# A change to a kernel

A Trainium2 kernel in raw Bass. Each change is traced through the code before it is run; then its result is given, and at the end why.

## The inputs

From the reference program:

~~~python
D_MODEL = 1024
BATCH = 1
SEQ = 512
DEPTH = 1
CHUNK = 64
EPS = 1e-6
D_RNN = 1024
RNN_BLOCKS = 8
RNN_BW = D_RNN // RNN_BLOCKS
CONV_W = 4
RG_C = 8.0
GLA_HEADS = 4
GLA_DK = 128
GLA_DV = 256
GLA_RANK = 16
GLA_TAU = 16.0
N_EXPERTS = 128
TOP_K = 8
D_EXPERT = 256
D_SHARED = 256
ROUTED_SCALE = 2.5
MOE_BLOCK = 64
IN_SPLITS = (D_RNN, D_RNN, GLA_HEADS * GLA_DK, GLA_HEADS * GLA_DK, GLA_HEADS * GLA_DV, GLA_HEADS * GLA_DV, GLA_RANK, D_MODEL, D_MODEL)
N_IN = 2 * D_RNN + 2 * GLA_HEADS * GLA_DK + 2 * GLA_HEADS * GLA_DV + GLA_RANK + 2 * D_MODEL
kernel_name = 'hybrid_rglru_gla_moe_adaln_encoder'
_drawn_inputs = setup_inputs
def setup_inputs(seed: int = 0) -> dict:
    key = jax.random.key(seed)
    ks = jax.random.split(key, 32)
    L, D = DEPTH, D_MODEL
    def nrm(k, shape, scale):
        return jax.random.normal(k, shape, jnp.float32) * scale
    def gain(k, shape):
        return 1.0 + 0.02 * jax.random.normal(k, shape, jnp.float32)
    a_pow = jax.random.uniform(ks[12], (L, D_RNN), jnp.float32, minval=0.9, maxval=0.999)
    a0 = a_pow ** (1.0 / RG_C)
    rg_lambda = jnp.log(a0) - jnp.log1p(-a0)
    return {
        'x': nrm(ks[0], (BATCH, SEQ, D), 1.0),
        'c': nrm(ks[1], (BATCH, D), 1.0),
        'ada_w': nrm(ks[2], (L, D, 6 * D), 0.5 * D ** -0.5),
        'ada_b': nrm(ks[3], (L, 6 * D), 0.02),
        'norm1_g': gain(ks[4], (L, D)),
        'w_in': nrm(ks[5], (L, D, N_IN), D ** -0.5),
        'conv_w': nrm(ks[6], (L, CONV_W, D_RNN), CONV_W ** -0.5),
        'conv_b': nrm(ks[7], (L, D_RNN), 0.02),
        'rg_wa': nrm(ks[8], (L, RNN_BLOCKS, RNN_BW, RNN_BW), RNN_BW ** -0.5),
        'rg_ba': nrm(ks[9], (L, D_RNN), 0.02),
        'rg_wx': nrm(ks[10], (L, RNN_BLOCKS, RNN_BW, RNN_BW), RNN_BW ** -0.5),
        'rg_bx': nrm(ks[11], (L, D_RNN), 0.02),
        'rg_lambda': rg_lambda,
        'gla_w_up': nrm(ks[13], (L, GLA_RANK, GLA_HEADS * GLA_DK), GLA_RANK ** -0.5),
        'gla_b_up': nrm(ks[14], (L, GLA_HEADS * GLA_DK), 0.02),
        'gla_norm_g': gain(ks[15], (L, GLA_HEADS, GLA_DV)),
        'w_branch_a': nrm(ks[16], (L, D_RNN, D), D_RNN ** -0.5),
        'w_branch_b': nrm(ks[17], (L, GLA_HEADS * GLA_DV, D), (GLA_HEADS * GLA_DV) ** -0.5),
        'w_out': nrm(ks[18], (L, D, D), D ** -0.5),
        'norm2_g': gain(ks[19], (L, D)),
        'router_w': nrm(ks[20], (L, D, N_EXPERTS), D ** -0.5),
        'router_b': nrm(ks[21], (L, N_EXPERTS), 0.01),
        'exp_w_gu': nrm(ks[22], (L, N_EXPERTS, D, 2 * D_EXPERT), D ** -0.5),
        'exp_w_down': nrm(ks[23], (L, N_EXPERTS, D_EXPERT, D), D_EXPERT ** -0.5),
        'shared_w_gu': nrm(ks[24], (L, D, 2 * D_SHARED), D ** -0.5),
        'shared_w_down': nrm(ks[25], (L, D_SHARED, D), D_SHARED ** -0.5),
        'final_g': gain(ks[26], (D,)),
    }
def setup_inputs(seed=0):
    import zlib
    import numpy as np
    out = dict(_drawn_inputs(seed))
    spreads = {}
    factors = {'norm1_g': 3.348,
     'rg_ba': 49.061,
     'rg_bx': 37.958,
     'gla_b_up': 7.915,
     'gla_norm_g': 22.325,
     'final_g': 7.63,
     'conv_b': 4.903,
     'norm2_g': 6.638,
     'router_b': 4.176}
    for name, (base, spread) in spreads.items():
        noise = np.random.default_rng([zlib.crc32(name.encode()), seed]).standard_normal(out[name].shape)
        drawn = base * np.exp(spread * noise) if base else spread * noise
        out[name] = __import__('jax').numpy.asarray(drawn.astype(out[name].dtype))
    for name, factor in factors.items():
        out[name] = (out[name] * factor).astype(out[name].dtype)
    return out
~~~

## The kernel

This version passes the check below. Parts that the changes do not touch are left out, as marked.

~~~python
from contextlib import ExitStack
import concourse.bass as bass
from concourse import mybir
ALU = mybir.AluOpType
ACT = mybir.ActivationFunctionType
F32 = mybir.dt.float32
F32R = mybir.dt.float32r
BF16 = mybir.dt.bfloat16
U32 = mybir.dt.uint32
AX_X = mybir.AxisListType.X
P = 128
T = 512
TT = T // P
D = 1024
KT = D // P
NC = 512
CHUNK = 64
NCHUNK = T // CHUNK
HEADS = 4
DK = 128
DV = 256
# ... lines 22 to 24 left out
RG_C = 8.0
EPS = 1e-6
# ... lines 27 to 40 stand in the diff
W_RX, W_RG, W_Q, W_K, W_V, W_OG, W_LR, W_GA, W_GB = 0, 1024, 2048, 2560, 3072, 4096, 5120, 5136, 6160
ADA_AFTER = {("yb", 0): (4, 5), ("ga", 0): (6,), ("ya", 0): (7,), ("ga", 1): (8, 9), ("out", 0): (10, 11)}
PIECES = 4
PK = KT // PIECES
# ... lines 45 to 86 left out
def layer_program(nc, x, c, ada_w, ada_b, norm1_g, w_in, conv_w, conv_b, rg_wa, rg_ba, rg_wx, rg_bx,
# ... lines 88 to 90 left out
    J = {name: n for n, (name, _) in enumerate(jobs)}
    emptied_by = [engine for _, engine in jobs]
    emptied_n = [emptied_by[:n + 1].count(emptied_by[n]) for n in range(len(jobs))]
    with ExitStack() as ctx:
        def sb(name, shape, dt=F32, where=ctx):
            return where.enter_context(nc.sbuf_tensor(name, shape, dt))
        def sem(name):
            return ctx.enter_context(nc.semaphore(name))
        psum = ctx.enter_context(nc.psum_tensor("psum", [P, BANKS, NC], F32))
# ... lines 100 to 106 left out
        iota_row = sb("iota_row", [P, P])
        block_start = sb("block_start", [P, TABLE])
# ... lines 109 to 111 left out
        rstd = sb("rstd", [P, 8])
        mods = sb("mods", [P, 8, NC])
# ... lines 114 to 124 stand in the diff
        scale_w = sb("scale_w", [P, 2, KT, NC], F32, scale_place)
        scale_place.close()
        w_hi = sb("w_hi", [P, SPLITS, PK, NC], F32R, mix)
        w_lo = sb("w_lo", [P, SPLITS, PK, NC], F32R, mix)
# ... lines 129 to 163 left out
        later = sb("later", [P, P], F32, mix)
        in_chunk = sb("in_chunk", [P, 2], F32, mix)
        state = tmp_tok[:, :, :].rearrange("p s (h v) -> p s h v", h=HEADS)
# ... lines 167 to 192 stand in the diff
        sel = sb("sel", [P, TT, E], F32, moe)
        slot = sb("slot", [P, TT, E], F32, moe)
        mask = sb("mask", [P, TT, E], F32, moe)
# ... lines 196 to 215 stand in the diff
        xg_more = router[:].rearrange("p k e -> p (k e)"), mods[:, 0:2].rearrange("p a n -> p (a n)")
# ... lines 217 to 227 stand in the diff
        dve_emptied = sem("dve_emptied")
        act_own = sem("act_own")
# ... lines 230 to 273 left out
        u2_out = [sem(f"u2_out{s}") for s in range(2)]
        fg_in = sem("fg_in")
# ... lines 276 to 284 left out
        rel_ready = sem("rel_ready")
        pick_ready = sem("pick_ready")
        idx_psum = sem("idx_psum")
        idx_ready = sem("idx_ready")
# ... lines 289 to 301 stand in the diff
        hT_ready = sem("hT_ready")
        y_psum = sem("y_psum")
# ... lines 304 to 310 stand in the diff
        w_ready = sem("w_ready")
# ... lines 312 to 314 left out
        slots_in = [[sem(f"slots_in{t}_{g}") for g in range(SUM_GROUPS)] for t in range(TT)]
# ... lines 316 to 318 left out
        def bank(name):
            return psum[:, J[name] % BANKS, :]
        def wait_job(eng, name):
            eng.wait_ge(job_done, J[name] + 1)
        def wait_emptied(eng, name):
            n = J[name]
            eng.wait_ge(act_emptied if emptied_by[n] == "act" else dve_emptied, emptied_n[n])
# ... lines 326 to 331 left out
            def settle(self):
                self.eng.wait_ge(self.s, self.n)
# ... lines 334 to 348 left out
        S = {name: n for n, name in enumerate(split_names)}
# ... lines 350 to 359 left out
        def split_hi(act, name, pieces=range(PIECES)):
# ... lines 361 to 370 left out
        def split_lo(dve, name, pieces=range(PIECES)):
            for p in pieces:
                at = place_of(name, p)
                dve.wait_ge(hi_ready, PIECES * S[name] + p + 1)
                dve.tensor_tensor(w_lo[:, at], raw(p), w_hi[:, at].bitcast(F32), ALU.subtract).then_inc(pieces_done, 1)
        expert_gu = exp_w_gu[0].rearrange("e (p k) f -> e p k f", k=KT)
        expert_dn = exp_w_down[0].rearrange("e (p j) n -> e p j n", j=2)
        slot_rows = [slot_dram[t * TILE_SLOTS:t * TILE_SLOTS + P * TOP_K].rearrange("(p r) d -> p r d", r=TOP_K) for t in range(TT)]
# ... lines 379 to 387 stand in the diff
        IDX = J["table"] % BANKS
        X0, GU, HT, Y0 = [(IDX + n) % BANKS for n in BANK_STEPS]
        moe_bank = lambda n: psum[:, n, :]
        def live_blocks(eng, ask=True):
            live_n = eng.value_load(live_count[0:1, 0:1], min_val=1, max_val=MOE_BLOCKS)
            with eng.Fori(0, SPANS) as span:
                with eng.If(live_n > span * (SPAN * UNROLL)):
                    with eng.Fori(0, SPAN) as group:
                        i = span * SPAN + group
                        for s in range(UNROLL):
                            b = i * UNROLL + s
                            if not ask:
                                yield i, s, b
                                continue
                            with eng.If(live_n > b):
                                yield i, s, b
                    eng.nop()
        block = ctx.enter_context(nc.Block())
        @block.sync
        def _(sp):
# ... lines 408 to 422 left out
            for n, (name, src) in enumerate(chunks):
                for p in range(PIECES):
                    if n:
                        sp.wait_ge(pieces_done, PIECES * (n - 1) + p + 1)
                    else:
# ... lines 428 to 474 stand in the diff
                if t == 3:
# ... lines 476 to 483 left out
        def _(pool):
            count = Own(pool, pool_own)
            def own(ins):
                count(ins)
                count.settle()
# ... lines 489 to 500 left out
            own(pool.affine_select(ident[:], ident[:], [[-1, P]], ALU.not_equal, 1.0, base=0, channel_multiplier=1))
            own(pool.affine_select(later[:], later[:], [[-1, P]], ALU.is_gt, 0.0, base=0, channel_multiplier=1))
            own(pool.affine_select(tri[:], tri[:], [[1, P]], ALU.is_gt, 0.0, base=0, channel_multiplier=-1))
            own(pool.memset(in_chunk[0:CHUNK, 0:1], 1.0))
            own(pool.memset(in_chunk[CHUNK:P, 1:2], 1.0))
            own(pool.iota(iota_row[:], [[1, P]], base=1, channel_multiplier=0, allow_small_or_imprecise_dtypes=True))
            own(pool.iota(block_start[:], [[P, TABLE]], base=0, channel_multiplier=0, allow_small_or_imprecise_dtypes=True))
            own(pool.memset(later[CHUNK:P, 0:CHUNK], 0.0))
            pool.nop().then_inc(consts_ready, 1)
            pool.wait_ge(row_sum, 3)
            pool.memset(wlr_lo.bitcast(F32), 0.0).then_inc(lr_zero, 1)
            wait_job(pool, ("out", 1, TT - 1))
            pool.memset(xg[:], 0.0).then_inc(xg_zero, 1)
            own(pool.iota(tok_cols[:, :, 0:1], [[0, TT], [0, 1]], base=0, channel_multiplier=1, allow_small_or_imprecise_dtypes=True))
            own(pool.iota(tok_cols[:, :, 1:2], [[P, TT], [0, 1]], base=-NO_ROW, channel_multiplier=0, allow_small_or_imprecise_dtypes=True))
            pool.nop().then_inc(xg_zero, 1)
# ... lines 517 to 535 left out
            def step(n):
                if not isinstance(n, int) or n > 0:
                    pool.wait_ge(step_done, n)
                pool.tensor_tensor(step_word[:], ones[0:1, 0:1], ones[0:1, 0:1], ALU.mult).then_inc(step_done, 1)
            def gather(n, s, at):
                pool.wait_ge(idx_ready, n + 1)
                step(at)
                pool.indirect_dma_start(rows_of(s), None, u2_dram, bass.IndirectOffsetOnAxis(row_idx[:, s], 0),
                                        bounds_check=T - 1, oob_is_err=False).then_inc(gathered[s], 16)
# ... lines 545 to 553 stand in the diff
                pool.indirect_dma_start(slot_dram, bass.IndirectOffsetOnAxis(add_idx[:, s % 2], 0), y_rows[:, s % 2], None,
                                        bounds_check=TT * TILE_SLOTS - 1, oob_is_err=False).then_inc(scattered[s % 2], 16)
        @block.scalar
        def _(act):
# ... lines 558 to 757 left out
            keep_turned(2)
# ... lines 759 to 814 stand in the diff
                act.activation(y_rows[:, s % 2], psum[:, Y0:Y0 + 2, :].rearrange("p g n -> p (g n)"), ACT.Copy, scale=row_w[:, s % 2:s % 2 + 1]).then_inc(y_ready, 1)
            for t in range(TT):
                act.wait_ge(h2_res, t + 1)
                act.activation(tmp_tok[:, 0], x_tok[:, t], ACT.Square, accum_out=stat[:, t:t + 1]).then_inc(sums3, 1)
                act.wait_ge(sums3, t + 1)
                act.activation(rstd[:, t:t + 1], stat[:, t:t + 1], ACT.Sqrt, bias=eps[:], scale=1.0 / D).then_inc(roots3, 1)
        @block.vector
        def _(dve):
# ... lines 823 to 1114 left out
            def shared_up(j):
                wait_job(dve, ("sgu", 2 * j + 1))
                wait_emptied(dve, ("sgu", 2 * j))
                tt(shT[:, j], sgate[:, j], bank(("sgu", 2 * j + 1)), ALU.mult).then_inc(dve_emptied, 1)
# ... lines 1119 to 1124 left out
            own.settle()
            ts(w_sum[:], w_sum[:], ROUTED_SCALE, None, ALU.mult).then_inc(w_part, 1)
# ... lines 1127 to 1135 stand in the diff
            dve.tensor_copy(slot[:].rearrange("p t e -> p (t e)"), bank("pos")).then_inc(dve_emptied, 1)
# ... lines 1137 to 1242 stand in the diff
                stt(row_w[:, s % 2:s % 2 + 1], got[:, s, 2:3], got[:, s, 3:4], got[:, s, 4:5], ALU.add, ALU.add).then_inc(w_ready, 1)
                dve.wait_ge(scattered[s % 2], (2 * i + s // 2) * 16 + 16)
                stt(add_idx[:, s % 2], row_idx[:, s], float(TOP_K), got[:, s, 5:6], ALU.mult, ALU.add).then_inc(add_ready, 1)
# ... lines 1246 to 1256 stand in the diff
                own.settle()
                stt(x_tok[:, t], x_tok[:, t], rstd[:, t:t + 1], row_a[:], ALU.mult, ALU.mult).then_inc(out_ready, 1)
            dve.wait_ge(fg_in, 16)
            for t in range(TT):
                rows = slots_of(t)
# ... lines 1262 to 1279 left out
        def _(pe):
# ... lines 1281 to 1439 left out
            def shared_product(t, ks):
                at = (t // 2 + 2 * (t % 2)) * P
                if ks[0] == 0:
# ... lines 1443 to 1450 stand in the diff
                wait_emptied(pe, ("u2T", t, 1))
                for k in range(KT):
                    mm = pe.matmul(bank("router")[:, t * E:(t + 1) * E], u2T[:, k, t * P:(t + 1) * P], router[:, k], start=(k == 0), stop=(k == KT - 1))
# ... lines 1454 to 1471 left out
            for t in range(TT):
                for i in range(t + 1):
                    mm = pe.matmul(bank("pos")[:, t * E:(t + 1) * E], tri[:] if i == t else ones_b[:], mask_b[:, i], start=(i == 0), stop=(i == t))
# ... lines 1475 to 1478 left out
            product("bstart_row", lambda k: nb_rep[:], lambda k: tri[:], dst=bank("bstart_row")[:, 0:E], tiles=1)
            shared_product(0, range(6, KT - 1))
            pe.wait_ge(over_ready, 1)
            product("table", lambda k: ones_b[:, 0:1], lambda k: over[:], dst=bank("table")[0:1, 0:TABLE], tiles=1)
# ... lines 1483 to 1493 stand in the diff
                if not isinstance(n, int) or n:
                    pe.wait_ge(xT_ready, n)
# ... lines 1496 to 1513 stand in the diff
            shared_product(2, range(3))
            find(1)
# ... lines 1516 to 1519 left out
            wait_emptied(pe, "bstart_row")
            turn_rows(0, 0, 16)
            shared_product(3, range(7))
# ... lines 1523 to 1549 stand in the diff
            pe.wait_ge(xT_ready, live_n + 2)
            pe.wait_ge(idx_ready, live_n + AHEAD)
            pe.wait_ge(h_ready, live_n + 1)
            pe.wait_ge(dve_emptied, emptied_by.count("dve"))
# ... lines 1554 to 1572 left out
def kernel(**inputs):
# ... lines 1574 to 1579 left out
    for name in _INS:
        a = _np.ascontiguousarray(inputs[name])
        arrays[f"in_{name}"] = a
        args.append(nc.dram_tensor(f"in_{name}", a.shape, _mybir.dt.from_np(a.dtype), kind="ExternalInput").ap())
# ... lines 1584 to 1587 left out
~~~

## The check

Each version is built for the chip and then run in the instruction-level simulator with its race detector on. The run must end, and the outputs must be finite and agree with the reference within bounds. A version can fail by a data race, a semaphore race, a deadlock, NaN or inf, wrong values, a read of memory that it has not written, or a refusal by the build. The simulator fills memory that was never written with NaN and refuses most reads of bytes that still belong to an earlier tile. The race detector takes semaphore waits and drains, with what follows from them, as order. Queue order serves between TensorE's matmuls and transposes, except in the row-tile case below; on another engine it does not order a compute instruction's write after an earlier compute instruction's read, whatever the distance. It also counts as data races, when nothing orders them, two engines on one PSUM bank and 32-partition quadrant, reads included; two matmuls from different row tiles of one tiling mode into one bank and quadrant; and two Pool instructions in which different Q7 cores both read or both write the same 16 partitions, the cores being counted from each operand's start partition. A wait on an engine's compute instruction covers its earlier compute instructions. Most reads of SBUF or PSUM bytes last written under another tensor's name are refused, padding included.

## Change 1, to the kernel above

~~~diff
--- before.py
+++ after.py
@@ -27,14 +27,19 @@
 E = 128
 TOP_K = 8
 DE = 256
-MOE_BLOCKS = (T * TOP_K - E) // P + E
+STREAMS = 2
+W = P // STREAMS
+PARTS = (T * TOP_K - E) // W + E
+MOE_BLOCKS = -(-PARTS // STREAMS)
 UNROLL, SPAN = 4, 4
 SPANS = -(-MOE_BLOCKS // (UNROLL * SPAN))
 AHEAD = 4
+STEPS = SPANS * SPAN * UNROLL + 2 * UNROLL
+STAGES = 3
 BANK_STEPS = 5, 7, 1, 2
 TILE_SLOTS = P * TOP_K + TOP_K
 NO_ROW = 2 * T
-TABLE = SPANS * SPAN * UNROLL + 2 * UNROLL
+TABLE = STREAMS * STEPS
 SUM_GROUPS = 4
 ROUTED_SCALE = 2.5
 BANKS = 8
@@ -114,11 +119,8 @@
         g2_row = mods[:, 6:8, :].rearrange("p a b -> p (a b)")
         row_a = sb("row_a", [P, D])
         tmp_tok = sb("tmp_tok", [P, 2, D])
-        ring_place = ExitStack()
-        ring = sb("ring", [P, 2, KT, NC], F32, ring_place)
-        ring_place.close()
-        gu_hi = sb("gu_hi", [P, 2, KT, 2 * DE], F32R)
         mix = ExitStack()
+        ring = sb("ring", [P, 2, KT, NC], F32, mix)
         uT_hi = sb("uT_hi", [P, KT, T], F32R, mix)
         uT_lo = sb("uT_lo", [P, KT, T], F32R, mix)
         scale_place = ExitStack()
@@ -167,26 +169,23 @@
         CW, CB, BA, BX, LAM, GN, AB, N1, CC = 0, 32, 40, 48, 56, 64, 72, 88, 96
         mix.close()
         moe = ExitStack()
-        lo_place = ExitStack()
-        slots_b = sb("slots_b", [P, TOP_K, D], F32, lo_place)
-        lo_place.close()
-        gu_lo = sb("gu_lo", [P, 2, KT, 2 * DE], F32R, moe)
-        raw_second = slots_b[:, TOP_K // 2:].rearrange("p k (a n) -> p (k a) n", a=2)
-        raw_place = ExitStack()
-        slots_c = sb("slots_c", [P, TOP_K, D], F32, raw_place)
-        raw_place.close()
-        gu_raw = sb("gu_raw", [P, KT, 2 * DE], F32, moe)
-        w_dn = sb("w_dn", [P, 3, 2, D], F32, moe)
+        slots_place = ExitStack()
+        slots = sb("slots", [P, 3, TOP_K, D], F32, slots_place)
+        slots_place.close()
+        stage = sb("stage", [P, STAGES, 6, D], F32, moe)
+        w_now = sb("w_now", [P, STREAMS, 6, D], F32, moe)
+        gu_part = lambda q, k: w_now[:, q, k // 2, (k % 2) * NC:(k % 2 + 1) * NC]
+        dn_part = lambda q, j, g: w_now[:, q, 4 + j, g * NC:(g + 1) * NC]
         u2T = ring[:, 1]
-        sgu_w = w_dn[:, 1:3].rearrange("p o j (a n) -> p (o j a) n", a=2)
-        xT_hi = sb("xT_hi", [P, 2, KT, P], F32R, moe)
-        xT_lo = sb("xT_lo", [P, 2, KT, P], F32R, moe)
+        sgu_w = ring[:, 0]
+        xT = sb("xT", [P, 2, KT, P], F32, moe)
+        square = xT[:, 0].rearrange("p k n -> p (k n)")
+        w_left = xT[:, 1, 0:TT]
         xg = sb("xg", [P, 2, D], F32, moe)
+        sdown_w = xg
         y_rows = tmp_tok
-        w_left = slots_b[:, TOP_K // 2, 0:TT * E].rearrange("p (t e) -> p t e", t=TT)
-        shT = sb("shT", [P, 2, T], F32, moe)
-        sdown_w = sb("sdown_w", [P, 2, D], F32, moe)
-        square = sdown_w[:, 0]
+        shT = mods[:, 4:6]
+        rows = sb("rows", [P, D], F32, moe)
         router = sb("router", [P, KT, E], F32, moe)
         bias_row = sb("bias_row", [P, E], F32, moe)
         scores = sb("scores", [P, TT, E], F32, moe)
@@ -196,20 +195,19 @@
         mask_b = sb("mask_b", [P, TT, E], BF16, moe)
         top8 = sb("top8", [P, TT, TOP_K], F32, moe)
         w3 = sb("w3", [P, 4, TT, E], BF16, moe)
-        n_col = sb("n_col", [P, 8], F32, moe)
+        n_col = sb("n_col", [P, 16], F32, moe)
         nb_rep = sb("nb_rep", [P, P], BF16, moe)
         over = sb("over", [P, TABLE], BF16, moe)
-        expert_of = mods[0:1, 2, 0:TABLE].bitcast(U32)
-        live_of = mods[0:1, 3, 0:TABLE].bitcast(U32)
+        step_expert = mods[0:1, 2, 0:TABLE].bitcast(U32)
+        step_load = mods[0:1, 2, 256:256 + TABLE].bitcast(U32)
+        step_loads = mods[0:1, 3, 0:TABLE].bitcast(U32)
         pick = scores[:, 0:2].bitcast(BF16).rearrange("p a (b n) -> p (a b) n", b=2)
-        pick_cols = sb("pick_cols", [P, TT, 6], BF16, moe)
+        pick_cols = sb("pick_cols", [P, TT, STREAMS, 6], BF16, moe)
         tok_cols = sb("tok_cols", [P, TT, 2], F32, moe)
         w_sum = sb("w_sum", [P, TT], F32, moe)
         got = sb("got", [P, UNROLL, 8], F32, moe)
-        rel = sb("rel", [P, TT, 1], F32, moe)
+        rel = sb("rel", [P, TT, STREAMS], F32, moe)
         row_idx = sb("row_idx", [P, UNROLL, 1], U32, moe)
-        order_of = mods[0:1, 4, 0:TABLE].bitcast(U32)
-        fresh_of = mods[0:1, 5, 0:TABLE].bitcast(U32)
         add_idx = sb("add_idx", [P, 2, 1], U32, moe)
         live_count = sb("live_count", [1, 1], U32, moe)
         row_w = sb("row_w", [P, 2], F32, moe)
@@ -217,11 +215,12 @@
         gate_h = sel[:, 0:2].rearrange("p a n -> p (a n)")
         h_tok = sel[:, 2:4].rearrange("p a n -> p (a n)")
         hT = mask[:, 0:2]
-        live_row = square[0:1, 0:TABLE]
-        expert_row = square[0:1, 256:512]
-        fresh_row = square[0:1, 512:768]
-        sgate = sdown_w[:, 1].rearrange("p (j n) -> p j n", j=2)
-        slots_a = ring[:].rearrange("p r (s a) n -> p (r s) (a n)", a=2)
+        live_row = rows[0:1, 0:TABLE]
+        expert_row = rows[0:1, 256:256 + TABLE]
+        fresh_row = rows[0:1, 512:512 + TABLE]
+        turn_row = rows[0:1, 768:768 + TABLE]
+        by_step = lambda row, q: row[:, 0:TABLE].rearrange("o (n q) -> o q n", q=STREAMS)[:, q]
+        sgate = tmp_tok[:, 0].rearrange("p (j n) -> p j n", j=2)
         moe.close()
         job_done = sem("job_done")
         act_emptied = sem("act_emptied")
@@ -289,13 +288,13 @@
         gathered = [sem(f"gathered{s}") for s in range(UNROLL)]
         xT_psum = sem("xT_psum")
         xT_ready = sem("xT_ready")
-        xT_hi_ready = sem("xT_hi_ready")
-        gu_in = [sem(f"gu_in{p}") for p in range(PIECES)]
-        second_in = [sem(f"second_in{p}") for p in range(PIECES)]
-        gu_hi_ready = sem("gu_hi_ready")
-        gu_split = sem("gu_split")
-        w_loaded = [sem(f"w_loaded{s}") for s in range(UNROLL)]
-        gu_done = sem("gu_done")
+        first_gu = [[sem(f"first_gu{q}_{g}") for g in range(2)] for q in range(STREAMS)]
+        first_dn = [sem(f"first_dn{q}") for q in range(STREAMS)]
+        gu_in = [sem(f"gu_in{g}") for g in range(2)]
+        dn_in = sem("dn_in")
+        gu_moved = [sem(f"gu_moved{g}") for g in range(2)]
+        dn_moved = sem("dn_moved")
+        gu_used = sem("gu_used")
         silu_done = sem("silu_done")
         h_ready = sem("h_ready")
         hT_psum = sem("hT_psum")
@@ -304,7 +303,6 @@
         y_ready = sem("y_ready")
         scattered = [sem(f"scattered{s}") for s in range(2)]
         found = sem("found")
-        sgu_used = sem("sgu_used")
         w_part = sem("w_part")
         w_done = sem("w_done")
         first_ready = sem("first_ready")
@@ -379,9 +377,9 @@
         def rows_of(s):
             return (xg[:, 0], xg[:, 1], *xg_more)[s % UNROLL]
         def slots_of(t):
-            return (slots_a, slots_b, slots_c)[t % 3]
-        def gu_of(w, order, p):
-            return w[:, bass.ds(order % 2, 1), PK * p:PK * p + PK].rearrange("p o k f -> p (o k) f")
+            return slots[:, t % 3]
+        def staged(load, first, n):
+            return stage[:, bass.ds((load + 1) % STAGES, 1), first:first + n].rearrange("p o a n -> p (o a) n")
         x_rows = x[0].rearrange("(t p) d -> p t d", p=P)
         SMALL = 1 + 2 * TT
         VECS = 9
@@ -428,47 +426,46 @@
                         sp.wait_ge(row_sum, 1)
                     sp.dma_start(raw(p), src[:, PK * p:PK * p + PK]).then_inc(piece_in[p], 16)
             sp.wait_ge(pieces_done, PIECES * len(chunks))
-            wait_job(sp, ("out", 1, TT - 1))
             sp.dma_start(sgu_w, k_major(shared_w_gu[0])).then_inc(shared_in[0], 16)
             wait_emptied(sp, ("out", 1, TT - 1))
-            def load_piece(e, p, to=gu_raw, landed=gu_in):
-                sp.dma_start(to[:, PK * p:PK * p + PK], expert_gu[bass.ds(e, 1), :, PK * p:PK * p + PK].rearrange("o p k f -> p (o k) f")).then_inc(landed[p], 16)
+            def gu_half(e, g):
+                return expert_gu[bass.ds(e, 1), :, 4 * g:4 * g + 4].rearrange("o p k f -> p (o k f)")
+            def dn_whole(e):
+                return expert_dn[bass.ds(e, 1)].rearrange("o p j n -> p (o j n)")
             sp.wait_ge(first_ready, 1)
-            first = sp.value_load(expert_of[0:1, 0:1], min_val=0, max_val=E - 1)
-            for p in range(PIECES):
-                load_piece(first, p)
-            sp.dma_start(w_dn[:, 0], expert_dn[bass.ds(first, 1)].rearrange("o p j n -> p (o j) n")).then_inc(w_loaded[0], 16)
+            experts = []
+            for q in range(STREAMS):
+                if q == 1:
+                    sp.wait_ge(first_ready, 2)
+                experts.append(sp.value_load(step_expert[0:1, q:q + 1], min_val=0, max_val=E - 1))
+                for g in range(2):
+                    sp.dma_start(w_now[:, q, 2 * g:2 * g + 2].rearrange("p a n -> p (a n)"), gu_half(experts[q], g)).then_inc(first_gu[q][g], 16)
+            for q in range(STREAMS):
+                sp.dma_start(w_now[:, q, 4:6].rearrange("p a n -> p (a n)"), dn_whole(experts[q])).then_inc(first_dn[q], 16)
+            for g in range(2):
+                sp.nop().then_inc(gu_in[g], 16)
+            sp.nop().then_inc(dn_in, 16)
             sp.wait_ge(tables_ready, 1)
-            def load_gu(b):
-                fresh = sp.value_load(fresh_of[0:1, bass.ds(b, 1)], min_val=0, max_val=1)
-                with sp.If(fresh > 0):
-                    e = sp.value_load(expert_of[0:1, bass.ds(b, 1)], min_val=0, max_val=E - 1)
-                    order = sp.value_load(order_of[0:1, bass.ds(b, 1)], min_val=0, max_val=E)
-                    for p in range(PIECES):
-                        sp.wait_ge(gu_split, order * PIECES + p + 1)
-                        load_piece(e, p)
-            def load_down(b, s):
-                with sp.If(live_n > b):
-                    e = sp.value_load(expert_of[0:1, bass.ds(b, 1)], min_val=0, max_val=E - 1)
-                    fresh = sp.value_load(fresh_of[0:1, bass.ds(b, 1)], min_val=0, max_val=1)
-                    order = sp.value_load(order_of[0:1, bass.ds(b, 1)], min_val=0, max_val=E)
-                    sp.wait_ge(y_psum, b + 1)
-                    sp.dma_start(w_dn[:, bass.ds(order % 3, 1)].rearrange("p o j n -> p (o j) n"), expert_dn[bass.ds(e, 1)].rearrange("o p j n -> p (o j) n"),
-                                 cond=fresh > 0, bounds_check="skip_entire_dma").then_inc(w_loaded[s], 16)
-            fresh = sp.value_load(fresh_of[0:1, 1:2], min_val=0, max_val=1)
-            with sp.If(fresh > 0):
-                second = sp.value_load(expert_of[0:1, 1:2], min_val=0, max_val=E - 1)
-                for p in range(PIECES):
-                    load_piece(second, p, raw_second, second_in)
+            def load(n, q):
+                turn = sp.value_load(step_load[0:1, bass.ds(STREAMS * n + q, 1)], min_val=0, max_val=TABLE)
+                with sp.If(turn > 0):
+                    e = sp.value_load(step_expert[0:1, bass.ds(STREAMS * n + q, 1)], min_val=0, max_val=E - 1)
+                    for g in range(2):
+                        sp.wait_ge(gu_in[g], turn * 16)
+                        sp.wait_ge(gu_moved[g], turn)
+                        sp.dma_start(staged(turn, 2 * g, 2).rearrange("p a n -> p (a n)"), gu_half(e, g)).then_inc(gu_in[g], 16)
+                    sp.wait_ge(dn_in, turn * 16)
+                    sp.wait_ge(dn_moved, turn)
+                    sp.dma_start(staged(turn, 4, 2).rearrange("p a n -> p (a n)"), dn_whole(e)).then_inc(dn_in, 16)
+            for i, s, b in live_blocks(sp, ask=False):
+                for q in range(STREAMS):
+                    load(b + 1, q)
             live_n = sp.value_load(live_count[0:1, 0:1], min_val=1, max_val=MOE_BLOCKS)
-            load_gu(2)
-            wait_job(sp, ("sgu", TT - 1))
-            load_down(1, 1)
-            for i, s, b in live_blocks(sp, ask=False):
-                load_gu(b + 3)
-                load_down(b + 2, (s + 2) % UNROLL)
+            sp.wait_ge(xT_psum, live_n + 2)
+            for s in range(UNROLL):
+                sp.wait_ge(gathered[s], (live_n + AHEAD - 1 - s) // UNROLL * 16 + 16)
+            sp.dma_start(row_a[:], final_g.rearrange("(o d) -> o d", o=1).broadcast_to([P, D])).then_inc(fg_in, 16)
             sp.dma_start(sdown_w[:], shared_w_down[0].rearrange("(j p) n -> p j n", p=P)).then_inc(shared_in[1], 16)
-            live_n = sp.value_load(live_count[0:1, 0:1], min_val=1, max_val=MOE_BLOCKS)
             sp.wait_ge(scattered[0], (live_n + 1) // 2 * 16 + 16)
             sp.wait_ge(scattered[1], live_n // 2 * 16 + 16)
             for t in range(TT):
@@ -545,9 +542,17 @@
             for n in range(AHEAD):
                 gather(n, n, n)
             pool.wait_ge(tables_ready, 1)
+            def move_down(n):
+                pool.wait_ge(y_psum, n + 3)
+                for q in range(STREAMS):
+                    turn = pool.value_load(step_load[0:1, bass.ds(STREAMS * n + q, 1)], min_val=0, max_val=TABLE)
+                    with pool.If(turn > 0):
+                        pool.wait_ge(dn_in, turn * 16 + 16)
+                        pool.tensor_copy(w_now[:, q, 4:6], staged(turn, 4, 2)).then_inc(dn_moved, 1)
             for i, s, b in live_blocks(pool):
                 pool.wait_ge(xT_psum, b + 1)
                 gather(b + AHEAD, s, 2 * b + AHEAD)
+                move_down(b + 1)
                 pool.wait_ge(y_ready, b + 3)
                 pool.wait_ge(add_ready, b + 1)
                 step(2 * b + AHEAD + 1)
@@ -759,56 +764,39 @@
             keep_turned(3)
             wait_job(act, "router")
             act.activation(scores[:].rearrange("p t e -> p (t e)"), bank("router"), ACT.Sigmoid).then_inc(act_emptied, 1)
-            act.dma_start(row_a[:], final_g.rearrange("(o d) -> o d", o=1).broadcast_to([P, D])).then_inc(fg_in, 16)
             def shared_gate(j):
                 wait_job(act, ("sgu", 2 * j))
                 act.activation(sgate[:, j], bank(("sgu", 2 * j)), ACT.Silu).then_inc(act_emptied, 1)
+            act.wait_ge(u2_out[0], 32)
             shared_gate(0)
-            def rows_hi(n, s):
+            def rows_turned(n, s):
                 act.wait_ge(xT_psum, n + 1)
-                act.activation(xT_hi[:, s % 2].rearrange("p k n -> p (k n)"), psum[:, X0:X0 + 2, :].rearrange("p g n -> p (g n)"), ACT.Copy).then_inc(xT_hi_ready, 1)
-            def first_hi(pieces):
-                for p in pieces:
-                    act.wait_ge(gu_in[p], 16)
-                    act.activation(gu_hi[:, 0, PK * p:PK * p + PK], gu_raw[:, PK * p:PK * p + PK], ACT.Copy).then_inc(gu_hi_ready, 1)
-            def second_hi():
-                fresh = act.value_load(fresh_of[0:1, 1:2], min_val=0, max_val=1)
-                with act.If(fresh > 0):
-                    for p in range(PIECES):
-                        if p < PIECES - 1:
-                            act.wait_ge(sgu_used, p + 1)
-                        else:
-                            wait_job(act, ("sgu", TT - 1))
-                        act.wait_ge(second_in[p], 16)
-                        act.nop().then_inc(gu_in[p], 16)
-                        act.activation(gu_hi[:, 1, PK * p:PK * p + PK], raw_second[:, PK * p:PK * p + PK], ACT.Copy).then_inc(gu_hi_ready, 1)
-            def expert_hi(n, pieces):
-                fresh = act.value_load(fresh_of[0:1, bass.ds(n, 1)], min_val=0, max_val=1)
-                with act.If(fresh > 0):
-                    order = act.value_load(order_of[0:1, bass.ds(n, 1)], min_val=0, max_val=E)
-                    for p in pieces:
-                        act.wait_ge(gu_in[p], order * 16 + 16)
-                        act.activation(gu_of(gu_hi, order, p), gu_raw[:, PK * p:PK * p + PK], ACT.Copy).then_inc(gu_hi_ready, 1)
+                act.activation(xT[:, s % 2].rearrange("p k n -> p (k n)"), psum[:, X0:X0 + 2, :].rearrange("p g n -> p (g n)"), ACT.Copy).then_inc(xT_ready, 1)
+            def move_second(n):
+                act.wait_ge(gu_used, 2 * n)
+                for q in range(STREAMS):
+                    turn = act.value_load(step_load[0:1, bass.ds(STREAMS * n + q, 1)], min_val=0, max_val=TABLE)
+                    with act.If(turn > 0):
+                        act.wait_ge(gu_in[1], turn * 16 + 16)
+                        act.activation(w_now[:, q, 2:4], staged(turn, 2, 2), ACT.Copy).then_inc(gu_moved[1], 1)
             def silu(n):
-                act.wait_ge(gu_done, n + 1)
+                act.wait_ge(gu_used, 2 * n + 2)
                 if not isinstance(n, int) or n:
                     act.wait_ge(h_ready, n)
                 act.activation(gate_h, moe_bank(GU)[:, 0:DE], ACT.Silu).then_inc(silu_done, 1)
             act.nop().then_inc(y_ready, 2)
-            first_hi(range(PIECES))
-            rows_hi(0, 0)
+            rows_turned(0, 0)
             shared_gate(1)
+            rows_turned(1, 1)
             act.wait_ge(tables_ready, 1)
-            second_hi()
-            rows_hi(1, 1)
             silu(0)
+            move_second(1)
             for i, s, b in live_blocks(act):
-                rows_hi(b + 2, s)
+                rows_turned(b + 2, s)
                 act.wait_ge(hT_psum, b + 1)
                 act.activation(hT.rearrange("p j n -> p (j n)"), moe_bank(HT)[:, 0:2 * P], ACT.Copy).then_inc(hT_ready, 1)
-                expert_hi(b + 2, range(PIECES - 1))
                 silu(b + 1)
-                expert_hi(b + 2, (PIECES - 1,))
+                move_second(b + 2)
                 act.wait_ge(w_ready, b + 1)
                 act.wait_ge(scattered[s % 2], (2 * i + s // 2) * 16 + 16)
                 act.wait_ge(y_psum, b + 4)
@@ -1127,9 +1115,9 @@
             wait_job(dve, "count")
             dve.tensor_copy(n_col[:, 0:1], bank("count")[:, 0:1]).then_inc(dve_emptied, 1)
             wait_emptied(dve, "count")
-            own(ts(n_col[:, 4:8], block_start[:, 0:TT], n_col[:, 0:1], None, ALU.is_lt))
-            own.settle()
-            own(dve.tensor_reduce(n_col[:, 1:2], n_col[:, 4:8], AX_X, ALU.add))
+            own(ts(n_col[:, 8:16], block_start[:, 0:T // W], n_col[:, 0:1], None, ALU.is_lt))
+            own.settle()
+            own(dve.tensor_reduce(n_col[:, 1:2], n_col[:, 8:16], AX_X, ALU.add))
             own.settle()
             ts(nb_rep[:], ones_b[:], n_col[:, 1:2], None, ALU.mult).then_inc(nb_ready, 1)
             wait_job(dve, "pos")
@@ -1137,106 +1125,97 @@
             wait_job(dve, "bstart_col")
             tt(n_col[:, 3:4], bank("bstart_col")[:, 0:1], n_col[:, 1:2], ALU.add).then_inc(dve_emptied, 1)
             wait_emptied(dve, "bstart_col")
-            own(ts(n_col[:, 3:4], n_col[:, 3:4], float(P), None, ALU.mult))
+            own(ts(n_col[:, 3:4], n_col[:, 3:4], float(W), None, ALU.mult))
             own.settle()
             wait_job(dve, "bstart_row")
-            ts(sel[:, 0], bank("bstart_row")[:, 0:E], float(P), 1.0, ALU.mult, ALU.add).then_inc(dve_emptied, 1)
+            ts(sel[:, 0], bank("bstart_row")[:, 0:E], float(W), 1.0, ALU.mult, ALU.add).then_inc(dve_emptied, 1)
             wait_emptied(dve, "bstart_row")
             ts(over[:], block_start[:], n_col[:, 3:4], None, ALU.is_ge).then_inc(over_ready, 1)
             own(dve.tensor_tensor_scan(w3[:, 3].rearrange("p t e -> p (t e)"), mask_b[:].rearrange("p t e -> p (t e)"),
                                        mask_b[:].rearrange("p t e -> p (t e)"), -1.0, ALU.add, ALU.bypass))
             wait_job(dve, "table")
-            own(ts(expert_row[:, 0:TABLE], bank("table")[0:1, 0:TABLE], float(E - 1), None, ALU.min))
-            own.settle()
-            own(dve.tensor_copy(expert_of, expert_row[:, 0:TABLE]))
+            own(ts(expert_row, bank("table")[0:1, 0:TABLE], float(E - 1), None, ALU.min))
+            ts(live_row, bank("table")[0:1, 0:TABLE], float(E), None, ALU.is_lt).then_inc(dve_emptied, 1)
+            own.settle()
+            wait_emptied(dve, "table")
+            own(dve.tensor_copy(by_step(step_expert, 0), expert_row[:, 0:STEPS]))
+            own(dve.tensor_reduce(n_col[0:1, 2:3], live_row.rearrange("o (n q) -> o q n", q=STREAMS)[:, 0], AX_X, ALU.add))
             own.settle()
             dve.nop().then_inc(first_ready, 1)
-            dve.nop().then_inc(gu_split, PIECES)
+            own(dve.tensor_copy(live_count[:], n_col[0:1, 2:3]))
+            own.settle()
+            steps = dve.value_load(live_count[0:1, 0:1], min_val=1, max_val=MOE_BLOCKS)
+            own(dve.tensor_copy(by_step(step_expert, 1), expert_row[:, bass.ds(steps, STEPS)]))
+            own.settle()
+            dve.nop().then_inc(first_ready, 1)
             own(tt(slot[:], slot[:], sel[:, 0:1].broadcast_to([P, TT, E]), ALU.add))
             own.settle()
             own(tt(slot[:], slot[:], mask_b[:], ALU.mult))
             dve.wait_ge(xg_zero, 2)
-            own(dve.tensor_copy(pick_cols[:, :, 0:2], tok_cols[:]))
+            for q in range(STREAMS):
+                own(dve.tensor_copy(pick_cols[:, :, q, 0:2], tok_cols[:]))
             dve.wait_ge(w_done, 1)
             own.settle()
             def pick_rows(n):
-                e = dve.value_load(expert_of[0:1, bass.ds(n, 1)], min_val=0, max_val=E - 1)
+                chosen = [dve.value_load(step_expert[0:1, bass.ds(STREAMS * n + q, 1)], min_val=0, max_val=E - 1) for q in range(STREAMS)]
                 if not isinstance(n, int) or n:
                     dve.wait_ge(idx_psum, n)
-                ts(rel[:], slot[:, :, bass.ds(e, 1)], block_start[:, bass.ds(n, 1)], None, ALU.subtract).then_inc(rel_ready, 1)
-                dve.tensor_copy(pick_cols[:, :, 2:6], w3[:, :, :, bass.ds(e, 1)].rearrange("p w t o -> p t (w o)")).then_inc(pick_ready, 1)
-                dve.wait_ge(rel_ready, n + 1)
-                tt(pick, iota_row[:].unsqueeze(1).broadcast_to([P, TT, P]), rel[:].broadcast_to([P, TT, P]), ALU.is_equal).then_inc(pick_ready, 1)
+                for q in range(STREAMS):
+                    ts(rel[:, :, q:q + 1], slot[:, :, bass.ds(chosen[q], 1)], block_start[:, bass.ds(steps * q + n, 1)], None, ALU.subtract).then_inc(rel_ready, 1)
+                for q in range(STREAMS):
+                    dve.tensor_copy(pick_cols[:, :, q, 2:6], w3[:, :, :, bass.ds(chosen[q], 1)].rearrange("p w t o -> p t (w o)")).then_inc(pick_ready, 1)
+                dve.wait_ge(rel_ready, STREAMS * n + STREAMS)
+                tt(pick.rearrange("p t (q w) -> p t q w", q=STREAMS), iota_row[:, 0:W].unsqueeze(1).unsqueeze(1).broadcast_to([P, TT, STREAMS, W]),
+                   rel[:].unsqueeze(3).broadcast_to([P, TT, STREAMS, W]), ALU.is_equal).then_inc(pick_ready, 1)
             def find_rows(n, s):
                 dve.wait_ge(idx_psum, n + 1)
                 dve.tensor_copy(got[:, s, 0:6], moe_bank(IDX)[:, 0:6]).then_inc(found, 1)
                 dve.wait_ge(found, n + 1)
                 stt(row_idx[:, s], got[:, s, 0:1], float(NO_ROW), got[:, s, 1:2], ALU.add, ALU.add).then_inc(idx_ready, 1)
-            def rows_lo(n, s):
-                dve.wait_ge(xT_hi_ready, n + 1)
-                tt(xT_lo[:, s % 2].rearrange("p k n -> p (k n)"), psum[:, X0:X0 + 2, :].rearrange("p g n -> p (g n)"),
-                   xT_hi[:, s % 2].rearrange("p k n -> p (k n)").bitcast(F32), ALU.subtract).then_inc(xT_ready, 1)
-            def first_lo(pieces):
-                for p in pieces:
-                    dve.wait_ge(gu_hi_ready, p + 1)
-                    at = slice(PK * p, PK * p + PK)
-                    tt(gu_lo[:, 0, at], gu_raw[:, at], gu_hi[:, 0, at].bitcast(F32), ALU.subtract).then_inc(gu_split, 1)
-            def second_lo(pieces):
-                fresh = dve.value_load(fresh_of[0:1, 1:2], min_val=0, max_val=1)
-                with dve.If(fresh > 0):
-                    for p in pieces:
-                        dve.wait_ge(gu_hi_ready, PIECES + p + 1)
-                        at = slice(PK * p, PK * p + PK)
-                        tt(gu_lo[:, 1, at], raw_second[:, at], gu_hi[:, 1, at].bitcast(F32), ALU.subtract).then_inc(gu_split, 1)
-            def expert_lo(n, pieces):
-                fresh = dve.value_load(fresh_of[0:1, bass.ds(n, 1)], min_val=0, max_val=1)
-                with dve.If(fresh > 0):
-                    order = dve.value_load(order_of[0:1, bass.ds(n, 1)], min_val=0, max_val=E)
-                    for p in pieces:
-                        dve.wait_ge(gu_hi_ready, order * PIECES + p + 1)
-                        tt(gu_of(gu_lo, order, p), gu_raw[:, PK * p:PK * p + PK], gu_of(gu_hi, order, p).bitcast(F32), ALU.subtract).then_inc(gu_split, 1)
+            def move_first(n):
+                dve.wait_ge(gu_used, 2 * n - 1)
+                for q in range(STREAMS):
+                    turn = dve.value_load(step_load[0:1, bass.ds(STREAMS * n + q, 1)], min_val=0, max_val=TABLE)
+                    with dve.If(turn > 0):
+                        dve.wait_ge(gu_in[0], turn * 16 + 16)
+                        dve.tensor_copy(w_now[:, q, 0:2], staged(turn, 0, 2)).then_inc(gu_moved[0], 1)
             def gated_up(n):
                 dve.wait_ge(silu_done, n + 1)
                 if not isinstance(n, int) or n:
                     dve.wait_ge(hT_psum, n)
                 tt(h_tok, gate_h, moe_bank(GU)[:, DE:2 * DE], ALU.mult).then_inc(h_ready, 1)
             def tables():
-                own(ts(live_row, bank("table")[0:1, 0:TABLE], float(E), None, ALU.is_lt))
-                ts(live_of[0:1, :], bank("table")[0:1, 0:TABLE], float(E), None, ALU.is_lt).then_inc(dve_emptied, 1)
+                own(ts(n_col[0:1, 3:4], n_col[0:1, 2:3], float(W), None, ALU.mult))
+                own(tt(fresh_row[:, 1:TABLE], expert_row[:, 1:TABLE], expert_row[:, 0:TABLE - 1], ALU.not_equal))
+                own(dve.memset(fresh_row[:, 0:1], 0.0))
                 own.settle()
-                own(dve.tensor_reduce(n_col[0:1, 2:3], live_row, AX_X, ALU.add))
-                own(dve.memset(fresh_row[:, 0:1], 1.0))
-                own(tt(fresh_row[:, 1:TABLE], expert_row[:, 1:TABLE], expert_row[:, 0:TABLE - 1], ALU.not_equal))
+                own(tt(fresh_row, fresh_row, live_row, ALU.mult))
                 own.settle()
-                own(dve.tensor_copy(live_count[:], n_col[0:1, 2:3]))
-                own(tt(fresh_row[:, 0:TABLE], fresh_row[:, 0:TABLE], live_row, ALU.mult))
+                for q in range(STREAMS):
+                    own(stt(by_step(turn_row, q), block_start[0:1, 0:STEPS], n_col[0:1, 3:4], fresh_row[:, bass.ds(steps * q, STEPS)], ALU.is_lt, ALU.mult))
                 own.settle()
-                own(dve.tensor_copy(fresh_of, fresh_row[:, 0:TABLE]))
-                own(dve.tensor_tensor_scan(live_row, fresh_row[:, 0:TABLE], fresh_row[:, 0:TABLE], -1.0, ALU.add, ALU.bypass))
+                own(dve.memset(turn_row[:, 0:STREAMS], 0.0))
                 own.settle()
-                own(dve.tensor_copy(order_of, live_row))
+                own(dve.tensor_tensor_scan(live_row, turn_row, turn_row, 0.0, ALU.add, ALU.bypass))
                 own.settle()
-                wait_emptied(dve, "table")
+                own(dve.tensor_copy(step_loads, live_row))
+                own(tt(step_load, live_row, turn_row, ALU.mult))
+                own.settle()
                 dve.nop().then_inc(tables_ready, 1)
             pick_rows(0)
             find_rows(0, 0)
+            pick_rows(1)
             tables()
-            pick_rows(1)
             find_rows(1, 1)
             pick_rows(2)
-            first_lo(range(2))
             shared_up(0)
             find_rows(2, 2)
-            first_lo(range(2, PIECES))
-            rows_lo(0, 0)
             pick_rows(3)
-            second_lo(range(2))
             find_rows(3, 3)
-            rows_lo(1, 1)
-            second_lo(range(2, PIECES))
             pick_rows(AHEAD)
+            shared_up(1)
             gated_up(0)
-            shared_up(1)
+            move_first(1)
             for i, s, b in live_blocks(dve):
                 dve.wait_ge(idx_ready, b + 1)
                 dve.wait_ge(y_ready, b + 1)
@@ -1246,11 +1225,9 @@
                 dve.wait_ge(w_ready, b + 1)
                 dve.wait_ge(add_ready, b + 1)
                 find_rows(b + AHEAD, s)
-                rows_lo(b + 2, s)
                 pick_rows(b + AHEAD + 1)
-                expert_lo(b + 2, range(PIECES - 1))
                 gated_up(b + 1)
-                expert_lo(b + 2, (PIECES - 1,))
+                move_first(b + 2)
             def normed(t):
                 dve.wait_ge(roots3, t + 1)
                 own(dve.reciprocal(rstd[:, t:t + 1], rstd[:, t:t + 1]))
@@ -1443,8 +1420,6 @@
                     start_job(("sgu", t))
                 for k in ks:
                     mm = pe.matmul(bank(("sgu", t)), sgu_w[:, k, at:at + P], u2T[:, k], start=(k == 0), stop=(k == KT - 1))
-                    if t == TT - 1 and k % PK == PK - 1 and k < KT - 1:
-                        mm.then_inc(sgu_used, 1)
                 if ks[-1] == KT - 1:
                     end_job(mm)
             def route(t):
@@ -1483,11 +1458,13 @@
             shared_product(0, range(KT - 1, KT))
             shared_product(1, range(6))
             def find(n):
-                pe.wait_ge(pick_ready, 2 * n + 2)
+                pe.wait_ge(pick_ready, (STREAMS + 1) * (n + 1))
                 if not isinstance(n, int) or n:
                     pe.wait_ge(idx_ready, n)
                 for t in range(TT):
-                    mm = pe.matmul(moe_bank(IDX)[:, 0:6], pick[:, t], pick_cols[:, t], start=(t == 0), stop=(t == TT - 1))
+                    for q in range(STREAMS):
+                        at = slice(q * W, q * W + W)
+                        mm = pe.matmul(moe_bank(IDX)[at, 0:6], pick[:, t, at], pick_cols[:, t, q], start=(t == 0), stop=(t == TT - 1))
                 mm.then_inc(idx_psum, 1)
             def turn_rows(n, s, uses):
                 pe.wait_ge(gathered[s], uses)
@@ -1496,18 +1473,19 @@
                 for k in range(KT):
                     mm = pe.transpose(moe_bank(X0 + k // 4)[:, (k % 4) * P:(k % 4 + 1) * P], rows_of(s)[:, bass.ds(k, P, KT)], ident[:])
                 mm.then_inc(xT_psum, 1)
-            def gate_up(n, s, order):
-                pe.wait_ge(xT_hi_ready, n + 1)
-                pe.wait_ge(gu_hi_ready, order * PIECES + PIECES)
-                for m, (w, rows) in enumerate(((gu_hi, xT_hi), (gu_hi, xT_lo), (gu_lo, xT_hi))):
-                    if m == 1:
-                        pe.wait_ge(xT_ready, n + 1)
-                    elif m == 2:
-                        pe.wait_ge(gu_split, order * PIECES + 2 * PIECES)
-                    for k in range(KT):
-                        mm = pe.matmul(moe_bank(GU), rows[:, s % 2, k], w[:, bass.ds(order % 2, 1), k].rearrange("p o n -> p (o n)"),
-                                       start=(k == 0 and m == 0), stop=(k == KT - 1 and m == 2))
-                mm.then_inc(gu_done, 1)
+            def gate_up(n, s, loads):
+                pe.wait_ge(xT_ready, n + 1)
+                for g in range(2):
+                    if loads is None:
+                        for q in range(STREAMS):
+                            pe.wait_ge(first_gu[q][g], 16)
+                    else:
+                        pe.wait_ge(gu_moved[g], loads + STAGES)
+                    for k in range(4 * g, 4 * g + 4):
+                        for q in range(STREAMS):
+                            at = slice(q * W, q * W + W)
+                            mm = pe.matmul(moe_bank(GU)[at, :], xT[:, s % 2, k, at], gu_part(q, k), start=(k == 0), stop=(k == KT - 1))
+                    mm.then_inc(gu_used, 1)
             pe.nop().then_inc(y_psum, 3)
             find(0)
             shared_product(1, range(6, KT))
@@ -1523,27 +1501,33 @@
             turn_rows(1, 1, 16)
             shared_product(3, range(7, KT))
             find(3)
-            gate_up(0, 0, 0)
+            for g in range(2):
+                pe.nop().then_inc(gu_moved[g], STAGES)
+            pe.nop().then_inc(dn_moved, STAGES)
+            gate_up(0, 0, None)
             wait_emptied(pe, ("sgu", 1))
             wait_emptied(pe, ("sgu", 2))
             pe.wait_ge(tables_ready, 1)
+            for q in range(STREAMS):
+                pe.wait_ge(first_dn[q], 16)
             for i, s, b in live_blocks(pe):
-                order = pe.value_load(order_of[0:1, bass.ds(b, 1)], min_val=0, max_val=E)
-                after = pe.value_load(order_of[0:1, bass.ds(b + 1, 1)], min_val=0, max_val=E)
+                loads = pe.value_load(step_loads[0:1, bass.ds(STREAMS * b + STREAMS - 1, 1)], min_val=0, max_val=TABLE)
+                after = pe.value_load(step_loads[0:1, bass.ds(STREAMS * b + 2 * STREAMS - 1, 1)], min_val=0, max_val=TABLE)
                 turn_rows(b + 2, (s + 2) % UNROLL, 16 * (i + (s + 2) // UNROLL) + 16)
-                find(b + AHEAD)
                 pe.wait_ge(h_ready, b + 1)
                 for j in range(2):
                     mm = pe.transpose(moe_bank(HT)[:, j * P:(j + 1) * P], h_tok[:, bass.ds(j, P, 2)], ident[:])
                 mm.then_inc(hT_psum, 1)
+                find(b + AHEAD)
                 gate_up(b + 1, s + 1, after)
                 pe.wait_ge(hT_ready, b + 1)
-                pe.wait_ge(w_loaded[s], 16 * i + 16)
+                pe.wait_ge(dn_moved, loads + STAGES)
                 pe.wait_ge(y_ready, b + 2)
                 for g in range(2):
                     for j in range(2):
-                        mm = pe.matmul(moe_bank(Y0 + g), hT[:, j], w_dn[:, bass.ds(order % 3, 1), j, g * NC:(g + 1) * NC].rearrange("p o n -> p (o n)"),
-                                       start=(j == 0), stop=(j == 1))
+                        for q in range(STREAMS):
+                            at = slice(q * W, q * W + W)
+                            mm = pe.matmul(moe_bank(Y0 + g)[at, :], hT[:, j, at], dn_part(q, j, g), start=(j == 0), stop=(j == 1))
                 mm.then_inc(y_psum, 1)
             live_n = pe.value_load(live_count[0:1, 0:1], min_val=1, max_val=MOE_BLOCKS)
             pe.wait_ge(y_ready, live_n + 2)
~~~

### Trace

1. The diff in order.
- Constants: STREAMS=2, W=64, PARTS=3968//64+128=190, MOE_BLOCKS=95, SPANS=6, STEPS=96+8=104, TABLE=208.
- Buffers: `ring` moves into `mix`. `slots`, `stage`, `w_now`, `xT` and `rows` replace the split weight buffers. `sdown_w` becomes `xg`, and `shT` becomes `mods[:, 4:6]`.
- Small tables: `n_col` has 16 columns, and `pick_cols` and `rel` gain a stream axis. `step_expert`, `step_load` and `step_loads` lie in `mods`.
- Semaphores: `first_gu`, `first_dn`, `dn_in`, `gu_moved`, `dn_moved` and `gu_used` are new.
- SP: first loads, then `load(b + 1, q)`, then late loads of `row_a` and `sdown_w`.
- Pool: `move_down`. ScalarE: `rows_turned`, `move_second`.
- VectorE: part counting with W, `tables`, `pick_rows`, `move_first`.
- TensorE: products in two halves of 64 output partitions.

2. PSUM halves. `moe_bank(GU)[at, :]` with `at` 0:64 and 64:128 uses quadrants 0-1 and 2-3. Both halves run `start=(k == 0)` in one bank. The Trainium skill's PSUM page limits the clearing to the quadrants written, so the second start leaves the first sum alone. K is 128 in both, so only the column tile differs. This is sound.

3. Does a stage load destroy `ring` while the shared products read it? `ring` is 32 KiB at the start of `mix`. `stage`, 24 KiB a slot, is the first lasting buffer of `moe`, at the same start. Turn 1 uses slot (1+1)%3=2, bytes 48-72 KiB, clear of `ring`. Turn 2 uses slot 0 and would overwrite it. Each load waits `gu_moved[g] >= turn` or `dn_moved >= turn`, and the initial 3 comes from TensorE behind `shared_product(3, range(7, KT))` and `find(3)`. Under the check, that wait covers the earlier TensorE instructions. Closed for the detector.

4. Stage counters. `gu_in[g]` starts at 16 by a nop and turn 1 waits 16. The load raises it to 32, and the mover waits 1*16+16=32. The mover raises `gu_moved` from 3 to 4, and TensorE waits loads+3=4. For turn 4 the load waits `gu_moved >= 4`, meaning turn 1 was moved out of the same slot 2. The counts agree.

5. Late loads into `xg` and `row_a`. SP waits `xT_psum >= live_n + 2`, so the last transposes are done. It also waits `gathered[s]` at (live_n+3-s)//4*16+16. With live_n=32 there are 36 gathers, 9 a slot: s=0 gives 35//4=8, so 144=9*16; s=3 gives 32//4=8, again 144. All gathers have landed before `sdown_w` is loaded. Closed.

6. Table widths. `step_expert` takes 208 words from 0, `step_load` 208 from 256 of the 512 in `mods[0:1, 2]`. The `rows` views start at 0, 256, 512 and 768, ending at 976 of 1024. `expert_row[:, bass.ds(steps, STEPS)]` with steps at most 95 ends at 199. Everything fits.

7. What values does `block_start` hold? The counting now uses parts of W=64:
`ts(n_col[:, 8:16], block_start[:, 0:T // W], n_col[:, 0:1], None, ALU.is_lt)`.
Eight thresholds 0, 64, ..., 448 are needed to get ceil(count/64). The only writer printed is `pool.iota(block_start[:], [[P, TABLE]], base=0, channel_multiplier=0, ...)`. No hunk changes it, and P is still 128. The row is therefore 0, 128, 256, 384, and so on up to 896 in these eight columns.

8. Could the step of 128 be compensated elsewhere? Expert starts are `ts(sel[:, 0], bank("bstart_row")..., float(W), 1.0, ...)`: 64 times the preceding parts, plus 1. Ends are `float(W)` times the cumulative parts. `over` compares `block_start` with these ends, and `rel` is `slot - block_start[steps * q + n]`. `iota_row[:, 0:W]` then matches only 1 to 64. No factor of two enters. An expert with 70 tokens gets one part, although it needs two.

9. Middle values by hand. Take experts with 1 to 64 tokens, one part each. Expert 0 owns slots 1-64, expert 1 owns 65-128, expert 2 owns 129-192. Column 0 has start 0 and chooses expert 0. Column 1 has start 128: the ends 64 and 128 are both at most 128, so it chooses expert 2 and covers 129-192. Expert 1 is chosen by no column, and its slots lie in no window. Any nonempty part that starts at 64 times an odd number is lost in the same way.

10. Does the run hang on this? With about 128 parts, about 64 columns are live. The even ones give `steps`=32, within 1 to 95. In `tables`, `block_start < n_col * W` is 128n < 2048, true only for n<16. Beyond step 15 no turn is set, so weights stop changing while rows go on. SP, ScalarE, VectorE and Pool skip on the same zero, and TensorE waits on the cumulative `step_loads`, which no longer grows. The semaphores still meet, so a deadlock does not follow. Weights are stale in the second half.

11. What becomes of the lost tokens? Scatter writes a row of `slot_dram` only through a matched `add_idx`. Unmatched lanes give 0, hence `NO_ROW`, and go out of bounds with `oob_is_err=False`. The final loads use `slot_rows[t]`, all P*TOP_K rows of a tile. A row belonging to expert 1 in step 9 was scattered by nobody. The passing code covers all eight choices of each token, so it needs no filling of these rows. No printed line fills them. Pool lines 517-535 are left out, and a fill there would turn this into finite wrong values.

12. Forecast. The fault is certain on every schedule: `block_start` keeps steps of 128 beneath arithmetic in parts of 64. Races in the staging and late loads close. The run should reach the summing stage, where `slot_dram` rows that no scatter wrote are read. NaN from those rows, or finite wrong sums if they had been filled, are the lesser readings.

Verdict before the run: it reads memory that it has not written, or goes out of bounds (chance of passing: 3 in 100).

### Result

The version failed with a data race.

~~~text
RaceCondition: Single-core race (core 0)
WRITE(stage) without proper synchronization with prior op READ(ring) which is PE instruction #2313, but this WRITE is only synchronized with PE instructions through #2312. The current op is SDMA packets on HWDGE queue of SP (qSPDynamicHW) engines 0,1,2,3,4,5,6,7,8,9,10,11,12,13,14,15 (#143 on engine 0).
Prior Instruction I-7825 :  PE Matmult wait:S[dve_emptied]>=70 out=[dt.float32@psum_set+2560:[[4096, 128], [1, 512]]] in=[dt.float32@ring_set+4096:[[8192, 128], [1, 512]], dt.float32@ring_set+384:[[8192, 128], [1, 128]]] start_tensor_calc=True stop_tensor_calc=False tile_size=(128, 128) tile_position=(0, 0) 
Current Instruction I-516 :  SP DMACopy out=[dt.float32@stage_set:R[SP_tmp_510][[18432, 128], [1, 2048]], R64[SP_bcreg0_lo:SP_bcreg0_hi]] in=[dt.float32@in_exp_w_gu_set:R[SP_tmp_514][[4096, 128], [1, 2048]], R64[SP_bcreg0_lo:SP_bcreg0_hi]] queue=qSPDynamicHW mode=Copy oob_is_err=True cce_op=AluOpType.bypass single_packet=False ant_dge_precooked=True  update:S[gu_in0]+=16
~~~

## Trying a fix

Both PE numbers belong to the prior READ. #2313 is the first matmul of `shared_product(3, range(7))`: psum+2560 is bank 5, ring+4096 is `u2T`, ring+384 is `at` for t=3. The writer is SP's load into `stage` for `gu_in[0]`, on bytes shared with `ring`. It waits `gu_moved[0] >= turn`, but the first `STAGES` counts come from the added `pe.nop()`, a sequencer instruction that does not signal completion of matmuls. Coverage to #2312 likely comes from `turn_rows(1, 1, 16)` waiting `xT_ready`, behind the last transpose of row block 0. The change dropped SP's `wait_job(sp, ("sgu", TT - 1))`. A wait of SP on a matmul's own increment cures this; one wait before its load loop serves all three stage semaphores, `dn_moved` included. Separately, step 7 holds: `block_start` still steps by P, so its iota is mended to W.

~~~diff
--- before.py
+++ after.py
@@ -458,4 +458,5 @@
                     sp.wait_ge(dn_moved, turn)
                     sp.dma_start(staged(turn, 4, 2).rearrange("p a n -> p (a n)"), dn_whole(e)).then_inc(dn_in, 16)
+            wait_job(sp, ("sgu", TT - 1))
             for i, s, b in live_blocks(sp, ask=False):
                 for q in range(STREAMS):
@@ -502,5 +503,5 @@
             own(pool.memset(in_chunk[CHUNK:P, 1:2], 1.0))
             own(pool.iota(iota_row[:], [[1, P]], base=1, channel_multiplier=0, allow_small_or_imprecise_dtypes=True))
-            own(pool.iota(block_start[:], [[P, TABLE]], base=0, channel_multiplier=0, allow_small_or_imprecise_dtypes=True))
+            own(pool.iota(block_start[:], [[W, TABLE]], base=0, channel_multiplier=0, allow_small_or_imprecise_dtypes=True))
             own(pool.memset(later[CHUNK:P, 0:CHUNK], 0.0))
             pool.nop().then_inc(consts_ready, 1)
~~~

The last shared product carries `job_done`, so every stage load now follows all reads of `ring`. No cycle appears: that product needs no stage load. `block_start` becomes 0, 64, ..., 13248, which matches the part counts, the ends and the windows, and `n < steps` in `tables`. No space or semaphore count changes. The risk is a later fault in the block loop or in the late loads, which the first run never reached. Chance of passing: 62 in 100.

The patched version passed the check.

The run confirms the two edits together; neither was tested alone, and no chip ran them. The `wait_job` cures the race but over-orders: turn 1's load, in slot 2 clear of `ring`, gives up its overlap with the last shared product. A wait taken in `load` only from turn 2 on would order the same reads of `ring`; it was not run. "Both PE numbers belong to the prior READ" is false: #2312 says how far the WRITE is ordered. The try's `xT_ready` account remains marked likely.

## Why change 1 failed

The PSUM page of the Trainium skill decides the case: a nop is a sequencer instruction, so its increment can fire while an earlier matmul is in flight. Before the change, the same `wait_job` stood before `load_down(1, 1)`.

Second rule: counts, starts and windows must use one unit. Parts of W=64 need thresholds 64 apart, which the `block_start` iota now gives.

A chip lacks the first order too. Whether bytes are actually spoiled depends on timing, not run.

The trace in hindsight. Step 3 went wrong. It asked about exactly this pair, slot 0 over `ring`, then closed with "that wait covers the earlier TensorE instructions", as if a nop's increment signalled completion. The printed nops, and the `wait_job(sp, ("sgu", TT - 1))` deleted from SP's list, showed it before the run. Step 4 counted the initial 3 correctly but never asked which instruction posts it. Step 12's "Races in the staging and late loads close" is therefore false.

Steps 7 to 9 found a separate fault by arithmetic that holds, and the patched version changes that step to W. Its consequence, unwritten `slot_dram` rows or wrong sums, was not run. Step 12 ranked it first, although its effect would surface only at the final sums, after the early stage load where the detector stopped.

To carry over. When a change frees a buffer for a DMA or another engine by a count that a nop posts, check which completions the nop's own engine had already waited for. For each wait deleted from the loading queue, ask which reads it alone protected.
